# A change to a kernel

A Trainium2 kernel in Tile. Each change is traced through the code before it is run; then its result is given, and at the end why.

## The inputs

From the reference program:

~~~python
D_MODEL = 1024
BATCH = 1
SEQ = 2048
DEPTH = 1
D_MIX = D_MODEL
D_GLA = D_MIX // 2
D_MLA = D_MIX - D_GLA
GLA_HEADS = 4
GLA_DV = D_GLA // GLA_HEADS
GLA_DK = GLA_DV // 2
GLA_QK = GLA_HEADS * GLA_DK
GLA_GATE_RANK = 16
GLA_TAU = 16.0
GLA_CHUNK = 64
MLA_HEADS = 4
MLA_DV = D_MLA // MLA_HEADS
MLA_D_NOPE = 128
MLA_D_ROPE = 64
MLA_Q_RANK = 256
MLA_KV_RANK = 128
ROPE_THETA = 10000.0
Q_BLOCK = 128
RMS_EPS = 1e-6
LN_EPS = 1e-5
DEEPNORM_ALPHA = (2.0 * DEPTH) ** 0.25
DEEPNORM_BETA = (8.0 * DEPTH) ** -0.25
IN_SPLITS = (GLA_QK, GLA_QK, D_GLA, D_GLA, GLA_GATE_RANK, GLA_GATE_RANK,
             MLA_Q_RANK, MLA_KV_RANK, MLA_D_ROPE, D_MLA)
IN_COLS = sum(IN_SPLITS)
kernel_name = "hymba_gla_mla_deepnorm_encoder"
~~~

The reference program's inputs, by name, type and shape:

~~~text
x: float32 [1, 2048, 1024]
positions: int32 [1, 2048]
w_in: float32 [1, 1024, 2528]
gla_wg2_fwd: float32 [1, 16, 256]
gla_bg_fwd: float32 [1, 256]
gla_wg2_bwd: float32 [1, 16, 256]
gla_bg_bwd: float32 [1, 256]
gla_norm_g: float32 [1, 128]
mla_q_norm_g: float32 [1, 256]
mla_w_uq: float32 [1, 256, 768]
mla_kv_norm_g: float32 [1, 128]
mla_w_ukv: float32 [1, 128, 1024]
w_out: float32 [1, 1024, 1024]
ln_g: float32 [1, 1024]
ln_b: float32 [1, 1024]
~~~

## The kernel

This version passes the check below. Parts that the changes do not touch are left out, as marked.

~~~python
import math
from contextlib import ExitStack
import numpy as np
import concourse.bass as bass
import concourse.tile as tile
from concourse import mybir
F32 = mybir.dt.float32
F32R = mybir.dt.float32r
I32 = mybir.dt.int32
AF = mybir.ActivationFunctionType
ALU = mybir.AluOpType
AX = mybir.AxisListType
PSUM = bass.MemoryType.PSUM
DRAM = bass.MemoryType.DRAM
P = 128
S = 2048
D = 1024
NK = D // P
NCH = S // P
H = 4
NA = 1056
W_PIECES = ((2, 2, 2, 2), (2, 2, 2, 2), (2, 2, 2, 2))
A_GROUPS = ((0, 288), (288, 384), (672, 384))
QB = 512
NQB = S // QB
NKT = S // P
KW = P + 4
TAU_INV = 1.0 / 16.0
RMS_EPS = 1e-6
LN_EPS = 1e-5
ALPHA = 2.0 ** 0.25
QK_SCALE = 192.0 ** -0.5
EXP_LN = "natural_log_exp_and_others"
LATE_GATES = (NCH - 1, NCH - 2, 0)
STORE_POOL = (0, 1)
W_POOL = (3, 5)
RND = 1.5 * 2.0 ** 23
PV_MODE = "dpdpndpd"
PV_LAST = {14: "ddpdnddd", 15: "ddddnddd"}
def _trunc(v, bits):
    m, e = math.frexp(v)
    h = math.ldexp(math.floor(m * 2 ** bits), e - bits)
    return h, v - h
class K:
    def __init__(self, tc, ins, out):
        self.tc, self.nc, self.ins, self.out = tc, tc.nc, ins, out
    def hi(self, dst, src, eng="act"):
        nc = self.nc
        if eng == "act":
            return nc.scalar.activation(dst, src, AF.Copy).ins
        else:
            return nc.vector.tensor_copy(dst, src).ins
    def lo(self, dst, src, hi, eng="dve"):
        e = self.nc.vector if eng == "dve" else self.nc.gpsimd
        return e.tensor_tensor(dst, src, hi.bitcast(F32), ALU.subtract).ins
    def after(self, *ins):
        s = ExitStack()
        for i in ins:
            s.enter_context(self.tc.issue_after(i))
        return s
    def mm3(self, out, ah, al, bh, bl, start=True, stop=True):
        mm = self.nc.tensor.matmul
        mm(out, ah, bh, start=start, stop=False)
        mm(out, ah, bl, start=False, stop=False)
        return mm(out, al, bh, start=False, stop=stop).ins
    def rsqrt(self, pool, u, n, name):
        nc = self.nc
        l = pool.tile([P, n], F32, tag=f"rs_l{n}", name=f"{name}_l")
        y = pool.tile([P, n], F32, tag=f"rs_y{n}", name=f"{name}_y")
        t = pool.tile([P, n], F32, tag=f"rs_t{n}", name=f"{name}_t")
        r = pool.tile([P, n], F32, tag=f"rs_r{n}", name=f"{name}_r")
# ... lines 72 to 78 left out
    def load_w(self, pool, stage, src, ncols, tag, k, lo_eng="dve", hi_eng="act", bufs=None):
        wh = pool.tile([P, ncols], F32R, tag=f"{tag}h{k}", name=f"{tag}h{k}")
        wl = pool.tile([P, ncols], F32R, tag=f"{tag}l{k}", name=f"{tag}l{k}")
        st = stage.tile([P, ncols], F32, tag=f"st{ncols}", name=f"{tag}s{k}", bufs=bufs)
        self.nc.sync.dma_start(st, src)
        self.hi(wh, st, hi_eng)
        self.lo(wl, st, wh, lo_eng)
        return wh, wl
    def load_ws(self, pool, srcs, ncols, tag, on_pool=()):
        names = lambda p: [f"{tag}{p}{k}" for k in range(NK)]
        raw = [pool.tile([P, ncols], F32, tag=tag, name=n) for n in names("r")]
        for r, src in zip(raw, srcs):
            self.nc.sync.dma_start(r, src)
        yield
        wh = [pool.tile([P, ncols], F32R, tag=tag, name=n) for n in names("h")]
        W = []
        for k, n in enumerate(names("l")):
            wl = pool.tile([P, ncols], F32R, tag=tag, name=n)
            self.hi(wh[k], raw[k])
            self.lo(wl, raw[k], wh[k], "pool" if k in on_pool else "dve")
            W.append((wh[k], wl))
        yield W
    def load_x(self, c, name, n=1, parts=1):
        xs = []
        for j in range(n):
            xf = self.xfp.tile([P, NK, P], F32, tag="xf", name=f"{name}f{n * c + j}", bufs=2)
            for k in range(0, NK, NK // parts):
                ks = slice(k, k + NK // parts)
                self.nc.sync.dma_start(xf[:, ks], self.ins["xT"][n * c + j][:, ks])
            xs.append(xf)
        return xs
    def split_x(self, pool, xs, c, name, eng="pool", parts=1):
        n = len(xs)
        xh = pool.tile([P, NK, n, P], F32R, tag="xh", name=f"{name}h{c}", bufs=2)
        xl = pool.tile([P, NK, n, P], F32R, tag="xl", name=f"{name}l{c}", bufs=2)
        for j, xf in enumerate(xs):
            for k in range(0, NK, NK // parts):
                ks = slice(k, k + NK // parts)
                self.hi(xh[:, ks, j], xf[:, ks])
                self.lo(xl[:, ks, j], xf[:, ks], xh[:, ks, j], eng)
        return xh, xl
    def run(self):
        tc, nc, ins = self.tc, self.nc, self.ins
        with ExitStack() as top:
            cp = top.enter_context(tc.tile_pool(name="const", bufs=1))
            self.cp = cp
            dp = top.enter_context(tc.tile_pool(name="scr", bufs=1, space=DRAM))
            self.qd_s = [dp.tile([P, H * P], F32, name=f"qd_s{c}") for c in range(NCH)]
            self.oi_s = [dp.tile([P, H * P], F32, name=f"oi_s{c}") for c in range(NCH)]
            self.su_s = [dp.tile([P, H * P], F32, name=f"su_s{c}") for c in range(NCH)]
            self.u_s = [dp.tile([P, H * P], F32, name=f"u_s{c}") for c in range(NCH)]
            self.qa_s = [[dp.tile([P, H, QB], F32, name=f"q{p}_s{b}") for p in "hl"] for b in range(NQB)]
            self.qr_s = [[dp.tile([H, 64, QB], F32, name=f"r{p}_s{b}") for p in "hl"] for b in range(NQB)]
            self.gm_s = [dp.tile([P, H, QB], F32, name=f"gm_s{b}") for b in range(NQB)]
            self.oa_s = [dp.tile([P, H, P], F32, name=f"oa_s{c}") for c in range(NCH)]
            self.rope_s = [dp.tile([P, NCH, n, 32], F32, name=f"rope_s{n}") for n in (1, 2)]
            self.r_s = [dp.tile([1, QB], F32, name=f"r_s{i}") for i in range(NQB * H)]
            self.ob_s = [dp.tile([P, H, QB], F32, name=f"ob_s{b}") for b in range(NQB)]
            ident = cp.tile([P, P], F32, name="ident")
            self.ident = ident
            self.gkv_c = cp.tile([P, 1], F32, name="gkv_c")
            self.gn_c = cp.tile([P, 1], F32, name="gn_c")
            self.cw = cp.tile([P, NCH, 3, H], F32, name="cw")
            psum = ExitStack()
            pspool = lambda n: psum.enter_context(tc.tile_pool(name=n, bufs=2, space=PSUM, reuse_waits="tile"))
            self.gp, self.ip, self.tr = pspool("gp"), pspool("ip"), pspool("tr")
            self.xfp = top.enter_context(tc.tile_pool(name="xfp", bufs=2, reuse_waits="tile"))
            edge = top.enter_context(tc.tile_pool(name="edge", bufs=1, side="right"))
            edge.tile([P, 8], F32, name="edge")
            wgs = ExitStack()
            self.wgp = wgs.enter_context(tc.tile_pool(name="wgp", bufs=1, side="right"))
            self.xab = wgs.enter_context(tc.tile_pool(name="xab", bufs=2, side="right"))
# ... lines 151 to 153 left out
            self.wz = top.enter_context(tc.tile_pool(name="wz", bufs=2 * NK + 1, reuse_waits="tile"))
            bcs = ExitStack()
            self.wm = bcs.enter_context(tc.tile_pool(name="wm", bufs=2 * NK + 1, reuse_waits="tile"))
            self.bc = bcs.enter_context(tc.tile_pool(name="bc", bufs=1, reuse_waits="tile"))
            self.wl = bcs.enter_context(tc.tile_pool(name="wl", bufs=2, reuse_waits="tile"))
            self.late_gates()
            wgs.close()
            rp = top.enter_context(tc.tile_pool(name="res", bufs=1, side="right", reuse_waits="tile"))
            self.ckvT_h = rp.tile([P, NKT, KW], F32R, name="ckvT_h")
            self.ckvT_l = rp.tile([P, NKT, KW], F32R, name="ckvT_l")
            self.kr = rp.tile([P, NKT, KW], F32R, name="krs")
            self.vh = rp.tile([P, NKT, P], F32R, name="vh")
            self.vl = rp.tile([P, NKT, P], F32R, name="vl")
            self.vf = {k: rp.tile([P, P], F32, name=f"vf{k}") for k in range(NKT) if PV_MODE[k // 2] == "n"}
# ... lines 168 to 170 left out
            self.wof = top.enter_context(tc.tile_pool(name="wof", bufs=NK + 1, side="right", reuse_waits="tile"))
            self.attention()
    def setup_q(self, w1, ps):
        nc, ins, bc = self.nc, self.ins, self.bc
        for t, n in ((self.gkv_c, "gkv_col"), (self.gn_c, "gn_col")):
            nc.sync.dma_start(t, ins[n])
        gq = bc.tile([P, 2], F32, name="gq")
        nc.sync.dma_start(gq, ins["gq_col"])
        gkv_b = w1.tile([P, P], F32, tag="ckv", name="gkv_b")
        nc.sync.dma_start(gkv_b, ins["gkv_bc"])
        t1 = w1.tile([P, 2, 512], F32, tag="qa", name="wkr")
# ... lines 182 to 185 left out
        wqT = w1.tile([P, H, 256], F32, tag="gm", name="wqT")
        nc.sync.dma_start(wqT, ins["wqT"])
        nc.vector.tensor_scalar(gq, gq, QK_SCALE, None, ALU.mult)
        yield
        for ct in range(2):
            nc.scalar.activation(wqr[:, ct], wqr[:, ct], AF.Copy, scale=gq[:, ct:ct + 1])
        self.hi(self.wqr_h, wqr)
        self.lo(self.wqr_l, wqr, self.wqr_h, "pool")
        for ct in range(2):
            yield
            pa = ps.tile([P, 512], F32, tag="tr", name=f"pabs{ct}")
            for h in range(H):
                nc.tensor.matmul(pa[:, h * P:(h + 1) * P], wqT[:, h, ct * P:(ct + 1) * P], wkT[:, h], start=True,
                                 stop=True)
            wa = w1.tile([P, H, P], F32, tag="og", name=f"wabs{ct}", bufs=2)
# ... lines 201 to 204 left out
            self.lo(self.wabs_l[:, ct], wa, self.wabs_h[:, ct], "pool")
        yield
    def rope_angles(self, pos_i, pos_f, invf, hpi):
        V = self.nc.vector
        V.tensor_copy(pos_f, pos_i)
        A, n, r2 = self.sin[:, :, 1, :], self.sin[:, :, 0, :], self.cos
        V.tensor_tensor(A, pos_f[:, :, None].to_broadcast([P, NCH, 32]),
                        invf[:, None, :].to_broadcast([P, NCH, 32]), ALU.mult)
        yield
        def nround(mod):
            V.tensor_scalar(n, A, 1.0 / mod, RND, ALU.mult, ALU.add)
            V.tensor_scalar(n, n, RND, None, ALU.subtract)
        def take(dst, c):
            V.scalar_tensor_tensor(dst, n, -c, dst, ALU.mult, ALU.add)
# ... lines 219 to 227 left out
        take(r2, m4)
        yield
        p1, rest = _trunc(twopi, 15)
        p2, p3 = _trunc(rest, 15)
# ... lines 232 to 234 left out
        take(r2, p3)
        yield
        V.tensor_tensor(A, A, r2, ALU.add)
        nround(twopi)
        take(A, p1)
        take(A, p2)
        take(A, p3)
        yield
        V.tensor_scalar(A, A, 3.1415925, -3.1415925, ALU.min, ALU.max)
        V.memset(hpi, math.pi / 2)
        V.scalar_tensor_tensor(r2, A, -1.0, A, ALU.mult, ALU.max)
        yield
    def rope_tiles(self, pool, name):
        self.cos = pool.tile([P, NCH, 32], F32, name=f"cos{name}")
        self.sin = pool.tile([P, NCH, 2, 32], F32, name=f"sin{name}")
    def rope_tables(self, hpi):
        tc, nc, V = self.tc, self.nc, self.nc.vector
        keep = tc.keep_in_program_order
        keep(nc.scalar.activation(self.sin[:, :, 1, :], self.sin[:, :, 1, :], AF.Sin))
        keep(nc.scalar.activation(self.cos, self.cos, AF.Sin, scale=-1.0, bias=hpi))
        keep(nc.scalar.preload_act_table_set(EXP_LN))
        V.tensor_scalar(self.sin[:, :, 0, :], self.sin[:, :, 1, :], -1.0, None, ALU.mult)
        nc.sync.dma_start(self.rope_s[0][:, :, 0], self.cos)
        nc.sync.dma_start(self.rope_s[1], self.sin)
    def sweep_a(self):
        tc, nc, ins, cp = self.tc, self.nc, self.ins, self.cp
        with ExitStack() as ctx:
            wp = ctx.enter_context(tc.tile_pool(name="wa", bufs=1, reuse_waits="tile"))
            xp, ip, tr, gp = self.xab, self.ip, self.tr, self.gp
            wa = [[wp.tile([P, NA], F32R, name=f"wa{p}{k}") for p in "hl"] for k in range(NK)]
            mask = wp.tile([P, P], I32, name="mask")
            rmask = wp.tile([P, H, P], F32, name="rmask")
            wgm = wp.tile([98, 1], F32, name="wgm")
            wg = wp.tile([98, H, P], F32R, name="wg")
            lrs = [wp.tile([P, 98], F32R, name=f"lr{i}") for i in range(2)]
            qbh = [wp.tile([P, H, 2, P], F32R, name=f"qbh{i}") for i in range(1)]
            qbl = [wp.tile([P, H, 2, P], F32R, name=f"qbl{i}") for i in range(1)]
            Sb = wp.tile([P, H, P], F32, name="Sb")
            pos_i = wp.tile([P, NCH], I32, name="pos_i")
            pos_f = wp.tile([P, NCH], F32, name="pos_f")
            invf = wp.tile([P, 32], F32, name="invf")
            hpi = wp.tile([P, 1], F32, name="hpi")
# ... lines 277 to 283 left out
            with tc.tile_pool(name="sta", bufs=1, reuse_waits="tile") as sta:
                xf = self.load_x(NCH - 1, "xa", 1, 2)
                xcur = self.split_x(xp, xf, NCH - 1, "xa", "dve", 2)
                wgf = sta.tile([98, H * P], F32, name="wgf")
                wgh = sta.tile([98, H * P], F32R, name="wgh")
                W, wdone = wa, []
                for g, (c0, n) in enumerate(A_GROUPS):
                    k = 0
                    for m in W_PIECES[g]:
                        st = sta.tile([P, m, n], F32, name=f"was{g}_{k}")
# ... lines 294 to 312 left out
            g1 = ctx.enter_context(tc.tile_pool(name="g1", bufs=1))
# ... lines 314 to 316 left out
            for i in range(NCH + 1):
# ... lines 318 to 339 left out
                for g, (c0, n) in enumerate(A_GROUPS):
                    if i == 0 and g == 2:
                        pt = gp.tile([P, 1024], F32, tag="gp", name=f"ipa{c}_{g}")
                    else:
                        pt = ip.tile([P, 512], F32, tag="ip", name=f"ipa{c}_{g}")
# ... lines 345 to 351 left out
                    if g == 0:
                        lr = lrs[i % 2]
                        with self.after(*(wdone[7][:1] if i == 0 else ())):
                            self.hi(lr[:, 0:32], pt[:, 0:32])
                            self.hi(lr[:, 64:96], pt[:, 0:32])
                            self.lo(lr[:, 32:64], pt[:, 0:32], lr[:, 0:32])
                        q2 = g1.tile([P, H, 2, 64], F32, tag="q2", name=f"q2_{c}", bufs=2)
# ... lines 359 to 361 left out
                    elif g == 1:
                        k2 = g1.tile([P, H, 2, 64], F32, tag="k2", name=f"k2_{c}", bufs=2)
                        self.hi(k2, pt[:, 0:256].rearrange("p (h o d) -> p h o d", h=H, o=1)
                                .to_broadcast([P, H, 2, 64]))
                        VV = g1.tile([P, H, 2, P], F32R, tag="VV", name=f"VV_{c}", bufs=2)
# ... lines 367 to 375 left out
                if 3 <= i < 3 + 5:
                    with self.after(cur["zdone"]):
                        next(rope)
                if i == 8:
                    self.rope_tables(hpi)
# ... lines 381 to 384 left out
    def gate(self, c, xh, xl, pool, wide=False):
        if wide:
            pg = self.gp.tile([P, 2, 512], F32, tag="gp", name=f"ipg{c}")[:, 0]
        else:
            pg = self.ip.tile([P, 512], F32, tag="ip", name=f"ipg{c}")
        for k in range(NK):
            self.mm3(pg, xh[:, k, 0], xl[:, k, 0], self.wgate[k][0], self.wgate[k][1],
                     start=(k == 0), stop=(k == NK - 1))
        u = self.silu(pool, pg, [P, 512], "gs" if pool is not self.wl else "ub", f"{c}")
        self.store(c).dma_start(self.u_s[c], u)
    def store(self, c):
        return self.nc.gpsimd if c in STORE_POOL else self.nc.sync
    def t512(self, d, name, dt=F32, bufs=1):
        return d["g1"].tile([P, H, P], dt, tag=name, name=f"{name}_{d['c']}", bufs=bufs)
    def ga_lrT(self, d):
        nc, c = self.nc, d["c"]
        tp = d["tr"].tile([P, 512], F32, tag="tr", name=f"lrT{c}")
        nc.tensor.transpose(tp[:98, :P], d["lr"].bitcast(F32), self.ident)
        d["lrT"] = d["g1"].tile([98, P], F32R, tag="lrT", name=f"lrTs{c}")
        self.hi(d["lrT"], tp[:98, :P])
    def ga_z(self, d):
        nc, c = self.nc, d["c"]
        V, Ac = nc.vector, nc.scalar
        rmask = d["rmask"]
        z = d["tr"].tile([P, 512], F32, tag="tr", name=f"z{c}")
# ... lines 410 to 422 left out
        cl = d["g1"].tile([P, 3, H], F32, tag="cl", name=f"cl{c}")
# ... lines 424 to 434 left out
    def ga_qk(self, d):
        nc, c = self.nc, d["c"]
        V = nc.vector
        f2 = lambda t: t.rearrange("p h t -> p (h t)")
        qbh, qbl = d["qbh"], d["qbl"]
        qT = d["tr"].tile([P, H, P], F32, tag="tr", name=f"qT{c}")
        for h in range(H):
            nc.tensor.transpose(qT[:, h], d["q2"][:, h].rearrange("p a d -> p (a d)"), self.ident)
        kT = d["tr"].tile([P, H, P], F32, tag="tr", name=f"kT{c}")
# ... lines 444 to 458 left out
    def ga_kt(self, d):
        nc, c = self.nc, d["c"]
        kt = d["tr"].tile([P, H, P], F32, tag="tr", name=f"kt{c}")
        for h in range(H):
            nc.tensor.transpose(kt[:, h], d["kd"][:, h], self.ident)
        kth = self.t512(d, "kth", dt=F32R)
        ktl = self.t512(d, "ktl", dt=F32R)
        self.hi(kth, kt)
        self.lo(ktl, kt, kth)
        d.update(kth=kth, ktl=ktl)
    def ga_intra(self, d):
        nc, c = self.nc, d["c"]
        Ap = d["gp"].tile([P, H, 2, P], F32, tag="gp", name=f"Ap{c}")
# ... lines 472 to 481 left out
    def ga_av(self, d):
        nc, c = self.nc, d["c"]
        mm = nc.tensor.matmul
        Ah, Al, VV = d["Ah"], d["Al"], d["VV"]
        Op = d["gp"].tile([P, H, 2, P], F32, tag="gp", name=f"Op{c}")
        for h in range(H):
            mm(Op[:, h], Ah[:, h], VV[:, h], start=True, stop=False)
            mm(Op[:, h, 0], Al[:, h], VV[:, h, 0], start=False, stop=True)
        oi = self.t512(d, "oi", bufs=2)
        nc.scalar.activation(oi, Op[:, :, 1], AF.Copy)
        nc.vector.tensor_tensor(oi, Op[:, :, 0], oi, ALU.add)
        self.store(c).dma_start(self.oi_s[c], oi.rearrange("p h t -> p (h t)"))
    def ga_state(self, d):
        nc, c = self.nc, d["c"]
        mm, V, G = nc.tensor.matmul, nc.vector, nc.gpsimd
        f2 = lambda t: t.rearrange("p h t -> p (h t)")
        kth, ktl, VV, Sb, cw = d["kth"], d["ktl"], d["VV"], d["Sb"], self.cw[:, c]
        Up = d["gp"].tile([P, H, 2, P], F32, tag="gp", name=f"Up{c}")
# ... lines 500 to 515 left out
    def late_gates(self):
        tc, nc, ins, bc = self.tc, self.nc, self.ins, self.bc
# ... lines 518 to 520 left out
        self.xch = bc.tile([P, NK, 2, P], F32R, name="xch")
        self.xcl = bc.tile([P, NK, 2, P], F32R, name="xcl")
        self.wqr_h = bc.tile([P, 2, 256], F32R, name="wqr_h")
        self.wqr_l = bc.tile([P, 2, 256], F32R, name="wqr_l")
        self.wabs_h = bc.tile([P, 2, H, P], F32R, name="wabs_h")
        self.wabs_l = bc.tile([P, 2, H, P], F32R, name="wabs_l")
        wm = self.load_ws(self.wm, [ins["wB"][k, :, 512:960] for k in range(NK)], 448, "wm")
        wz = self.load_ws(self.wz, [ins["wB"][k, :, 960:1472] for k in range(NK)], 512, "wz", (3,))
        next(wm)
        self.xlate.append(self.split_x(self.xab, self.xraw, NCH - 2, "xb", "dve"))
        next(wz)
        xc = self.load_x(0, "xc", 2)
        self.Wm = next(wm)
        self.gate(NCH - 1, *self.xlate[0], self.wl)
        self.split_c(xc[0], 0, "dve")
        self.gate(NCH - 2, *self.xlate[1], self.wl, True)
        self.split_c(xc[1], 1, "dve")
        self.Wz = next(wz)
    def split_c(self, xf, j, eng="pool"):
        self.hi(self.xch[:, :, j], xf)
        self.lo(self.xcl[:, :, j], xf, self.xch[:, :, j], eng)
    def sweep_c(self):
        tc, nc, ins = self.tc, self.nc, self.ins
        with ExitStack() as ctx:
            w1 = ctx.enter_context(tc.tile_pool(name="wk2", bufs=1, reuse_waits="tile"))
            sm = ctx.enter_context(tc.tile_pool(name="smc", bufs=2, reuse_waits="tile"))
            ip, tr, gp = self.ip, self.tr, self.gp
            Wm, Wz = self.Wm, self.Wz
            NST = NCH // 2
            Sf = w1.tile([64, H, P], F32, name="Sf")
# ... lines 551 to 553 left out
            G = [dict(c=c, Sf=Sf, w1=w1, sm=sm, tr=tr, gp=gp) for c in range(NCH)]
            self.gb_load(G[0])
            with tc.high_priority(300):
                self.gb_prep(G[0])
            setup = self.setup_q(w1, tr)
            next(setup)
            L = None
            for st in range(NST):
                qb, qo = st // 2, (st % 2) * 256
                c0, c1 = 2 * st, 2 * st + 1
                cqT_h = w1.tile([P, 2, 2, P], F32R, tag="cqT_h", name=f"cqT_h{st}")
                cqT_l = w1.tile([P, 2, 2, P], F32R, tag="cqT_l", name=f"cqT_l{st}")
# ... lines 566 to 570 left out
                def lat(j, hooks):
                    c = cur[j]["c"]
                    pm = ip.tile([P, 512], F32, tag="ip", name=f"ipm{c}")
                    for k in range(NK):
                        self.mm3(pm[:, :448], xh[:, k, j], xl[:, k, j], Wm[k][0], Wm[k][1],
                                 start=(k == 0), stop=(k == NK - 1))
                        for f in hooks.get(k, ()):
                            f()
                    self.ml_norm(cur[j], pm)
                def prep1():
                    with self.after(*((L["tdone"][0], L["qdone"]) if L else ())):
                        self.gb_prep(G[c1])
                last = st == NST - 1
# ... lines 584 to 593 left out
                else:
                    for k in (1, 3, 5):
                        zhooks[k] += [lambda: next(setup)]
                self.gb_load(G[c1])
                lat(0, hooks)
# ... lines 599 to 613 left out
                pz = gp.tile([P, H, 256], F32, tag="gp", name=f"pz{st}")
# ... lines 615 to 623 left out
                if st == 0:
                    split(xs[0], 0, "dve")
                gm = self.silu(w1, pz, [P, H, 256], "gm", f"{st}")
                nc.sync.dma_start(self.gm_s[qb][:, :, qo:qo + 256], gm)
                if last:
                    self.absorb(cur[1])
# ... lines 630 to 638 left out
                L = cur[1]
    def absorb(self, d):
        nc, st, w1 = self.nc, d["st"], d["w1"]
        qb, qo = st // 2, (st % 2) * 256
        pq = self.gp.tile([P, H, 256], F32, tag="gp", name=f"pq{st}")
# ... lines 644 to 649 left out
        qh = w1.tile([P, H, 256], F32R, tag="qa", name=f"qah{st}", bufs=1)
        ql = w1.tile([P, H, 256], F32R, tag="gm", name=f"qal{st}", bufs=1)
# ... lines 652 to 655 left out
    def store_qr(self, d):
        st = d["st"]
        qb, qo = st // 2, (st % 2) * 256
        for t, dst in zip(d["qrT"], self.qr_s[qb]):
            for pr in range(2):
                self.nc.sync.dma_start(
                    dst[2 * pr:2 * pr + 2, :, qo:qo + 256].rearrange("h d t -> (h d) t"),
                    t[:, pr].rearrange("p a t -> p (a t)").bitcast(F32))
    def silu(self, pool, g, shape, tag, name):
        nc = self.nc
        t = pool.tile(shape, F32, tag=tag, name=f"{tag}{name}", bufs=2 if tag == "ub" else 1)
        nc.scalar.activation(t, g, AF.Exp, scale=-1.0)
        nc.scalar.activation(t, t, AF.Ln, bias=1.0)
        nc.scalar.activation(t, t, AF.Exp, scale=-1.0)
        nc.vector.tensor_tensor(t, g, t, ALU.mult)
        return t
    def gb_load(self, d):
        nc, c = self.nc, d["c"]
        f2 = lambda t: t.rearrange("p h t -> p (h t)")
        SU = self.wl.tile([P, H, P], F32, tag="SU", name=f"SU{c}")
        nc.sync.dma_start(f2(SU), self.su_s[c])
        qd = self.wl.tile([P, H, P], F32, tag="qdb", name=f"qdb{c}")
        nc.sync.dma_start(f2(qd), self.qd_s[c])
        oi = self.wl.tile([P, H, P], F32, tag="oib", name=f"oib{c}")
        nc.sync.dma_start(f2(oi), self.oi_s[c])
        u = self.wl.tile([P, H, P], F32, tag="ub", name=f"ub{c}")
        nc.sync.dma_start(f2(u), self.u_s[c])
        d.update(SU=SU, qd=qd, oi=oi, u=f2(u))
    def gb_prep(self, d):
        nc, c, w1, Sf, SU, qd = self.nc, d["c"], d["w1"], d["Sf"], d["SU"], d["qd"]
        V, G = nc.vector, nc.gpsimd
        cw = self.cw[0:64, c]
        M = w1.tile([64, H, P], F32, tag="Mb", name=f"Mb{c}")
# ... lines 689 to 692 left out
        qh = w1.tile([P, H, P], F32R, tag="qhb", name=f"qhb{c}")
        ql = w1.tile([P, H, P], F32R, tag="qlb", name=f"qlb{c}")
        self.hi(qh, qd)
        self.lo(ql, qd, qh)
        MM = w1.tile([P, H, 2, P], F32R, tag="MMb", name=f"MMb{c}")
# ... lines 698 to 701 left out
    def gb_inter(self, d):
        nc, c, qh, ql, MM, oi = self.nc, d["c"], d["qh"], d["ql"], d["MM"], d["oi"]
        mm, V = nc.tensor.matmul, nc.vector
        Op = d["gp"].tile([P, H, 2, P], F32, tag="gp", name=f"Ob{c}")
# ... lines 706 to 710 left out
        d["og"] = sq = d["w1"].tile([P, H, P], F32, tag="og", name=f"og{c}", bufs=2)
        nc.scalar.activation(sq, oi, AF.Square)
        ss = d["sm"].tile([P, H], F32, tag="ss", name=f"ss{c}")
        V.tensor_reduce(ss, sq, AX.X, ALU.add)
        V.tensor_scalar(ss, ss, 1.0 / P, RMS_EPS, ALU.mult, ALU.add)
        d["r"] = self.rsqrt(d["sm"], ss, H, f"rg{c}")
    def gb_norm(self, d):
        nc, c, r, oi, og = self.nc, d["c"], d["r"], d["oi"], d["og"]
        u3 = d["u"].rearrange("p (h d) -> p h d", h=H)
        for h in range(H):
            nc.vector.scalar_tensor_tensor(og[:, h], oi[:, h], r[:, h:h + 1], u3[:, h], ALU.mult, ALU.mult)
    def gb_out(self, d):
        nc, c = self.nc, d["c"]
        ot = d["tr"].tile([P, H, P], F32, tag="tr", name=f"ot{c}")
        for h in range(H):
            nc.tensor.transpose(ot[:, h], d["og"][:, h], self.ident)
        oT = d["w1"].tile([P, H, P], F32, tag="oT", name=f"oT{c}", bufs=1)
        nc.scalar.activation(oT, ot, AF.Copy, scale=self.gn_c[:, 0:1])
        nc.sync.dma_start(self.oa_s[c], oT)
    def ml_norm(self, d, pm):
        nc, c, w1, sm = self.nc, d["c"], d["w1"], d["sm"]
        V, Ac = nc.vector, nc.scalar
        sq = w1.tile([P, 256], F32, tag="sqm", name=f"sqm{c}")
        ss = sm.tile([P, 2], F32, tag="ssm", name=f"ssm{c}")
        Ac.activation(sq, pm[:, 0:256], AF.Square, accum_out=ss[:, 0:1])
        Ac.activation(sq[:, 0:P], pm[:, 256:384], AF.Square, accum_out=ss[:, 1:2])
        V.tensor_scalar(ss[:, 0:1], ss[:, 0:1], 1.0 / 256, RMS_EPS, ALU.mult, ALU.add)
        V.tensor_scalar(ss[:, 1:2], ss[:, 1:2], 1.0 / 128, RMS_EPS, ALU.mult, ALU.add)
        r = self.rsqrt(sm, ss, 2, f"rm{c}")
        cq = w1.tile([P, 256], F32, tag="cq", name=f"cq{c}")
        Ac.activation(cq, pm[:, 0:256], AF.Copy, scale=r[:, 0:1])
        ckv = self.vf[c] if c in self.vf else w1.tile([P, P], F32, tag="ckv", name=f"ckv{c}")
        Ac.activation(ckv, pm[:, 256:384], AF.Copy, scale=r[:, 1:2])
        kr = w1.tile([P, 1, 64], F32, tag="krf", name=f"krf{c}")
        self.rope(kr, pm[:, 384:448].rearrange("p (h d) -> p h d", h=1), c, 1, w1)
        krs = w1.tile([P, 2, 64], F32R, tag="krs", name=f"krs{c}")
        act = self.hi(krs[:, 0], kr[:, 0])
        d["ndone"] = act, self.lo(krs[:, 1], kr[:, 0], krs[:, 0])
        if c not in self.vf:
            self.hi(self.vh[:, c], ckv)
            self.lo(self.vl[:, c], ckv, self.vh[:, c])
        d.update(cq=cq, ckv=ckv, krs=krs)
    def ml_T(self, d):
        nc, c, j = self.nc, d["c"], d["j"]
        tp = d["tr"].tile([P, 4, P], F32, tag="tr", name=f"tm{c}")
        nc.tensor.transpose(tp[:, 0], d["cq"][:, 0:P], self.ident)
        nc.tensor.transpose(tp[:, 1], d["cq"][:, P:2 * P], self.ident)
        nc.tensor.transpose(tp[:, 2], d["ckv"], self.ident)
        nc.tensor.transpose(tp[:, 3], d["krs"].rearrange("p a d -> p (a d)").bitcast(F32), self.ident)
        self.hi(d["cqT_h"][:, :, j], tp[:, 0:2])
        self.lo(d["cqT_l"][:, :, j], tp[:, 0:2], d["cqT_h"][:, :, j])
        self.hi(self.ckvT_h[:, c, :P], tp[:, 2])
        dve = self.lo(self.ckvT_l[:, c, :P], tp[:, 2], self.ckvT_h[:, c, :P])
        d["tdone"] = self.hi(self.kr[:, c, :P], tp[:, 3]), dve
    def ml_q(self, d):
        c, j, w1 = d["c"], d["j"], d["w1"]
        pq = d["tr"].tile([P, 512], F32, tag="tr", name=f"pqr{c}")
        for ct in range(2):
            self.mm3(pq[:, :256], d["cqT_h"][:, ct, j], d["cqT_l"][:, ct, j], self.wqr_h[:, ct], self.wqr_l[:, ct],
                     start=(ct == 0), stop=(ct == 1))
        qr = w1.tile([P, H, 64], F32, tag="qrf", name=f"qrf{c}")
        with self.tc.high_priority(300):
            d["qdone"] = self.rope(qr, pq[:, :256].rearrange("p (h d) -> p h d", h=H), c, H, w1)
        d["qr"] = qr
    def ml_qT(self, d):
        nc, c, j = self.nc, d["c"], d["j"]
        tq = d["tr"].tile([P, 4, P], F32, tag="tr", name=f"tq{c}")
        for pr in range(2):
            nc.tensor.transpose(tq[:, pr], d["qr"][:, 2 * pr:2 * pr + 2].rearrange("p h d -> p (h d)"), self.ident)
        if j == 0:
            d["qrT"] += [d["w1"].tile([P, 2, 2, P], F32R, tag=f"qrT{p}", name=f"qrT{p}{d['st']}") for p in "hl"]
        self.hi(d["qrT"][0][:, :, j], tq[:, 0:2])
        self.lo(d["qrT"][1][:, :, j], tq[:, 0:2], d["qrT"][0][:, :, j])
    def rope(self, dst, src, c, n, pool):
        V = self.nc.vector
        t = pool.tile([P, n, 2, 32], F32, tag=f"rope{n}", name=f"rope{n}_{c}")
        s4 = src.rearrange("p h (a d) -> p h a d", a=2)
        d4 = dst.rearrange("p h (a d) -> p h a d", a=2)
        cos = self.cos[:, c, None, :].to_broadcast([P, 2 * n, 32])
        V.tensor_tensor(dst.rearrange("p h (a d) -> p (h a) d", a=2),
                        src.rearrange("p h (a d) -> p (h a) d", a=2), cos, ALU.mult)
        sin = self.sin[:, c]
        for a in range(2):
            V.tensor_tensor(t[:, :, a], s4[:, :, 1 - a], sin[:, None, a].to_broadcast([P, n, 32]), ALU.mult)
        return V.tensor_tensor(d4, d4, t, ALU.add).ins
    def attention(self):
        tc, nc = self.tc, self.nc
        mm = nc.tensor.matmul
        V, G, Ac = nc.vector, nc.gpsimd, nc.scalar
        LEAD = 3
        NP = NKT // 2
        with ExitStack() as ctx:
            qp = self.wz
            sp = ctx.enter_context(tc.tile_pool(name="sp", bufs=NP + LEAD + 1, reuse_waits="tile"))
            bp = ctx.enter_context(tc.tile_pool(name="bp", bufs=2, reuse_waits="tile"))
            pM = ctx.enter_context(tc.tile_pool(name="pM", bufs=1, space=PSUM, reuse_waits="tile"))
            pO = ctx.enter_context(tc.tile_pool(name="pO", bufs=2, space=PSUM, reuse_waits="tile"))
            pX = ctx.enter_context(tc.tile_pool(name="pX", bufs=1, space=PSUM, reuse_waits="tile"))
            pS = ctx.enter_context(tc.tile_pool(name="pS", bufs=2, space=PSUM, reuse_waits="tile"))
            blocks = [(h, b) for b in range(NQB) for h in range(H)]
            stt = {}
            def fetch(i):
                h, b = blocks[i]
                q = []
                for p, src in zip("hl", self.qa_s[b]):
                    q.append(qp.tile([P, QB], F32R, tag="wz", name=f"q{p}{i}"))
                    nc.sync.dma_start(q[-1].bitcast(F32), src[:, h])
                for p, src in zip("hl", self.qr_s[b]):
                    q.append(qp.tile([P, QB], F32R, tag="wz", name=f"r{p}{i}"))
                    for r in (slice(0, 64), slice(64, 128)):
                        nc.sync.dma_start(q[-1][r].bitcast(F32), src[h])
                stt[i] = dict(q=q, s=[None] * NP)
            def s_pair(i, j):
                d = stt[i]
                qh, ql, rh, rl = d["q"]
                ps = pS.tile([P, 2, QB], F32, tag="pS", name=f"pS{i}_{j}")
                for e in range(2):
                    kh, kl, kr = (t[:, 2 * j + e, :P] for t in (self.ckvT_h, self.ckvT_l, self.kr))
                    mm(ps[:, e], kh, qh, start=True, stop=False)
                    mm(ps[:, e], kh, ql, start=False, stop=False)
                    mm(ps[:, e], kl, qh, start=False, stop=False)
                    mm(ps[:, e], kr, rh, start=False, stop=False)
                    self.smi = mm(ps[:, e], kr, rl, start=False, stop=True).ins
                s = sp.tile([P, 2, QB], F32, tag="s", name=f"s{i}_{j}")
                d["copy"] = self.cpi = Ac.activation(s, ps, AF.Copy).ins
                src = s if i == 0 else ps
                if j > 0:
                    if j == 1:
                        d["rm"] = self.xfp.tile([P, 2, QB], F32, tag="xf", name=f"rm{i}")
                    self.mxi = V.tensor_tensor(d["rm"], src, d["s"][0] if j == 1 else d["rm"], ALU.max).ins
                d["s"][j] = s
                if j == NP - 1:
                    rm = d["rm"]
                    V.tensor_tensor(rm[:, 0], rm[:, 0], rm[:, 1], ALU.max)
            def max_cols(i, behind):
                d = stt[i]
                x = pX.tile([P, 4, P], F32, tag="x", name=f"mx{i}")
                with self.after(*behind):
                    for e in range(4):
                        nc.tensor.transpose(x[:, e], d["rm"][:, 0, e * P:(e + 1) * P], self.ident)
                d["mc"] = bp.tile([P, 4], F32, tag="mc", name=f"mc{i}")
                V.tensor_reduce(d["mc"], x, AX.X, ALU.max)
            def max_rows(i, behind):
                d = stt[i]
                d["mb"] = mb = pM.tile([P, QB], F32, tag="mb", name=f"mb{i}")
                with self.after(*behind):
                    for e in range(4):
                        nc.tensor.transpose(mb[:, e * P:(e + 1) * P], d["mc"][:, e:e + 1].to_broadcast([P, P]),
                                            self.ident)
            def pv_pair(i, j):
                d = stt[i]
                s = d["s"][j]
                V.tensor_tensor(s, s, d["mb"][:, None, :].to_broadcast([P, 2, QB]), ALU.subtract)
                Ac.activation(s, s, AF.Exp)
                mode = PV_LAST.get(i, PV_MODE)[j]
                if mode != "n":
                    ph = bp.tile([P, 2, QB], F32R, tag="ph", name=f"ph{i}_{j}")
                    pl = bp.tile([P, 2, QB], F32R, tag="pl", name=f"pl{i}_{j}")
                    d["act"] = self.hi(ph, s)
                    lo = self.lo(pl, s, ph, "pool" if mode == "p" else "dve")
                if j == 0:
                    d["acc"] = bp.tile([P, 2, QB], F32, tag="acc", name=f"acc{i}")
                    d["o"] = pO.tile([P, QB], F32, tag="o", name=f"o{i}")
                    d["s0"] = s
                else:
                    with self.after(*([lo] if mode == "p" else [])):
                        d["pool"] = G.tensor_tensor(d["acc"], d["s0"] if j == 1 else d["acc"], s, ALU.add).ins
                if j == NP - 1:
                    fin = finish(i)
                    next(fin)
                for e in range(2):
                    kt = 2 * j + e
                    if mode == "n":
                        l = mm(d["o"], self.vf[kt], s[:, e], start=(kt == 0), stop=(kt == NKT - 1)).ins
                    else:
                        l = self.mm3(d["o"], self.vh[:, kt], self.vl[:, kt], ph[:, e], pl[:, e],
                                     start=(kt == 0), stop=(kt == NKT - 1))
                self.pvi = l
                if j == NP - 1:
                    self.pv_end = d["act"], d["pool"]
                    for dt in FIN:
                        todo[NP * i + j + dt] = fin
                elif NP * i + j in todo:
                    next(todo.pop(NP * i + j))
            def finish(i):
                h, b = blocks[i]
                d = stt.pop(i)
                acc = d["acc"]
                G.tensor_tensor(acc[:, 0], acc[:, 0], acc[:, 1], ALU.add)
                yield
                oh = bp.tile([P, QB], F32R, tag="ofh", name=f"ofh{i}", bufs=1)
                ol = bp.tile([P, QB], F32R, tag="ofl", name=f"ofl{i}", bufs=1)
                with self.after(self.cpi):
                    self.hi(oh, d["o"])
                self.lo(ol, d["o"], oh)
                x = pX.tile([P, 4, P], F32, tag="x", name=f"sx{i}")
                with self.after(self.pvi):
                    for e in range(4):
                        nc.tensor.transpose(x[:, e], acc[:, 0, e * P:(e + 1) * P], self.ident)
                rc = bp.tile([P, 4], F32, tag="rc", name=f"rc{i}")
                V.tensor_reduce(rc, x, AX.X, ALU.add)
                V.reciprocal(rc, rc)
                nc.sync.dma_start(self.r_s[i].rearrange("o (e p) -> p (o e)", p=P), rc)
                gm = bp.tile([P, QB], F32, tag="gm", name=f"gma{i}", bufs=1)
                nc.sync.dma_start(gm, self.gm_s[b][:, h])
                rb = bp.tile([P, QB], F32, tag="rb", name=f"rb{i}", bufs=1)
                nc.sync.dma_start(rb, self.r_s[i].to_broadcast([P, QB]))
                yield
                y = pX.tile([P, QB], F32, tag="x", name=f"y{i}")
                hs = slice(h * P, (h + 1) * P)
                with self.after(self.pvi, self.mxi):
                    self.mm3(y, wv_h[:, hs], wv_l[:, hs], oh, ol)
                    V.tensor_tensor(gm, gm, rb, ALU.mult)
                V.tensor_tensor(gm, y, gm, ALU.mult)
                nc.sync.dma_start(self.ob_s[b][:, h], gm)
                yield
            nb = len(blocks)
            todo, FIN = {}, (1, 7)
            wo = self.wo = []
            fetch(0)
            fetch(1)
            wv = bp.tile([P, H * P], F32, tag="ofh", name="wvf", bufs=1)
            nc.sync.dma_start(wv, self.ins["wv"])
            wv_h = bp.tile([P, H * P], F32R, name="wv_h", bufs=1)
            wv_l = bp.tile([P, H * P], F32R, name="wv_l", bufs=1)
            Ac.activation(wv, wv, AF.Copy, scale=self.gkv_c[:, 0:1])
            self.hi(wv_h, wv)
            self.lo(wv_l, wv, wv_h, "pool")
            for t in range(nb * NP + NP + LEAD):
                i, j = divmod(t, NP)
                if i < nb:
                    if j == 4 and 1 <= i <= NK:
                        wo.append(self.wof.tile([P, D], F32, tag="wo", name=f"wof{i - 1}"))
                        nc.sync.dma_start(wo[-1], self.ins["wO"][i - 1])
                    s_pair(i, j)
                    if j == 1 and i > 0:
                        max_rows(i - 1, [self.smi])
                    if j == 4 and i + 2 < nb:
                        fetch(i + 2)
                t2 = t - NP - LEAD
                w = t - nb * NP
                if w == 3 - NP:
                    op = OutProj(self, ctx, qp, bp, sp, pS, pO)
                    first = [op.load(0)]
                elif w == 0:
                    first.append(op.load(1))
                if w >= 0 and w < NK:
                    op.split(w)
                if t2 >= 0:
                    pv_pair(*divmod(t2, NP))
                if j == 0 and 0 < i <= nb:
                    max_cols(i - 1, [self.pvi] if t2 >= 0 else [])
                    if i == nb:
                        max_rows(i - 1, [])
                if w >= 1 and w <= NK:
                    for o in first:
                        op.part(o, w - 1)
            closing = [todo[t2] for t2 in sorted(todo)]
            next(closing[0])
            for o in first:
                op.load_res(o)
            for o in first:
                op.residual(o, 0)
                op.residual(o, 1)
                op.finish(o)
            with self.after(*self.pv_end):
                nxt = op.load(2)
            op.load_res(nxt)
            for c in range(2, NCH):
                o = nxt
                if c < NCH - 1:
                    with self.after(*self.pv_end):
                        nxt = op.load(c + 1)
                    op.load_res(nxt)
                op.product(o)
                op.finish(o)
                if c == 4:
                    next(closing[1])
class OutProj:
    def __init__(self, kern, ctx, qp, bp, sp, ps, ps2):
        self.k, self.nc, self.qp, self.bp, self.sp, self.ps, self.ps2 = kern, kern.nc, qp, bp, sp, ps, ps2
        self.sm = ctx.enter_context(kern.tc.tile_pool(name="smo", bufs=2, reuse_waits="tile"))
        self.W = []
        self.ln = None
    def slot(self, name, dt=F32):
        return self.sp.tile([P, 2, 512], dt, tag="s", name=name)
    def split(self, k):
        kern = self.k
        wf = kern.wo[k]
        wh = self.slot(f"woh{k}", F32R).rearrange("p a d -> p (a d)")
        kern.hi(wh, wf)
        wl = kern.wof.tile([P, D], F32R, tag="wo", name=f"wol{k}")
        kern.lo(wl, wf, wh, "pool" if k in W_POOL else "dve")
        self.W.append((wh, wl))
    def load(self, c):
        kern, nc = self.k, self.nc
        of = kern.xfp.tile([P, 2, 4, P], F32, tag="xf", name=f"of{c}")
        nc.sync.dma_start(of[:, 0], kern.oa_s[c])
        nc.sync.dma_start(of[:, 1], kern.ob_s[c // 4][:, :, (c % 4) * P:(c % 4 + 1) * P])
        oh, ol = [], []
        for j in range(2):
            oh.append(self.qp.tile([P, 4, P], F32R, tag="wz", name=f"oh{c}_{j}"))
            ol.append(self.qp.tile([P, 4, P], F32R, tag="wz", name=f"ol{c}_{j}"))
            kern.hi(oh[j], of[:, j])
            kern.lo(ol[j], of[:, j], oh[j], "pool")
        return dict(c=c, oh=oh, ol=ol)
    def load_res(self, o):
        c = o["c"]
        o["xr"] = self.bp.tile([P, 2, 512], F32, tag="pl", name=f"xr{c}")
        self.nc.sync.dma_start(o["xr"], self.k.ins["x"][c * P:(c + 1) * P].rearrange("p (a d) -> p a d", a=2))
    def part(self, o, k, ns=(0, 1)):
        wh, wl = self.W[k]
        if "ps" not in o:
            ps = self.ps.tile([P, 2, 512], F32, tag="pS", name=f"po{o['c']}")
            o["ps"] = [ps[:, 0], ps[:, 1]]
        for n in ns:
            self.k.mm3(o["ps"][n], o["oh"][k // 4][:, k % 4], o["ol"][k // 4][:, k % 4], wh[:, n * 512:(n + 1) * 512],
                       wl[:, n * 512:(n + 1) * 512], start=(k == 0), stop=(k == NK - 1))
    def product(self, o):
        o["ps"] = [self.ps2.tile([P, 512], F32, tag="o", name=f"pn{o['c']}"),
                   self.ps.tile([P, 2, 512], F32, tag="pS", name=f"po{o['c']}")[:, 0]]
        for n in range(2):
            for k in range(NK):
                self.part(o, k, (n,))
            self.residual(o, n)
    def residual(self, o, n):
        nc, c = self.nc, o["c"]
        if n == 0:
            o["rr"] = self.bp.tile([P, 2, 512], F32, tag="acc", name=f"rr{c}")
            o["bn"] = self.sm.tile([P, 2, 6], F32, tag="bn", name=f"bn{c}")
        rr = o["rr"][:, n]
        nc.vector.scalar_tensor_tensor(rr, o["xr"][:, n], ALPHA, o["ps"][n], ALU.mult, ALU.add)
        nc.vector.bn_stats(o["bn"][:, n], rr)
    def finish(self, o):
        kern, nc, sm = self.k, self.nc, self.sm
        V, Ac = nc.vector, nc.scalar
        c, rr = o["c"], o["rr"]
        if self.ln is None:
            self.ln = [self.slot(n) for n in ("lng", "lnb")]
            for t, n in zip(self.ln, ("ln_g", "ln_b")):
                nc.sync.dma_start(t, kern.ins[n].rearrange("p (a d) -> p a d", a=2))
        mv = sm.tile([P, 2], F32, tag="mv", name=f"mv{c}")
        u = sm.tile([P, 1], F32, tag="u", name=f"u{c}")
        V.bn_aggr(mv, o["bn"])
        V.tensor_scalar(u, mv[:, 1:2], LN_EPS, None, ALU.add)
        for n in range(2):
            V.scalar_tensor_tensor(rr[:, n], rr[:, n], mv[:, 0:1], self.ln[0][:, n], ALU.subtract, ALU.mult)
        rs = kern.rsqrt(sm, u, 1, f"ln{c}")
        for n in range(2):
            V.scalar_tensor_tensor(rr[:, n], rr[:, n], rs, self.ln[1][:, n], ALU.mult, ALU.add)
            nc.sync.dma_start(kern.out[c * P:(c + 1) * P, n * 512:(n + 1) * 512], rr[:, n])
def layouts(inputs):
    g = {k: np.asarray(v) for k, v in inputs.items()}
    x = g["x"][0]
    w = g["w_in"][0]
    cols = np.cumsum([0, 256, 256, 512, 512, 16, 16, 256, 128, 64, 512])
    q, k, v, gate, lrf, lrb, cq, ckv, kr, mg = (slice(cols[i], cols[i + 1]) for i in range(10))
    cat = lambda *s: np.concatenate([w[:, t] for t in s], axis=1)
    a = {}
    a["x"] = x
    a["xT"] = x.reshape(NCH, P, NK, P).transpose(0, 3, 2, 1)
    a["wA"] = cat(lrf, lrb, q, k, v).reshape(NK, P, NA)
    a["wB"] = cat(gate, cq, ckv, kr, mg).reshape(NK, P, 1472)
    a["wO"] = g["w_out"][0].reshape(NK, P, D)
    wg = np.zeros((32, H, 2, 64), np.float32)
    wg[0:16, :, 0] = g["gla_wg2_fwd"][0].reshape(16, H, 64)
    wg[16:32, :, 1] = g["gla_wg2_bwd"][0].reshape(16, H, 64)
    bg = np.stack([g["gla_bg_fwd"][0].reshape(H, 64), g["gla_bg_bwd"][0].reshape(H, 64)], axis=1)
    wg, bg = wg.reshape(32, H * P), bg.reshape(1, H * P)
    a["wg"] = np.concatenate([wg, wg, wg, bg, bg], axis=0)
    wgm = np.zeros((98, 1), np.float32)
    wgm[64:96] = -1.0
    wgm[97] = -1.0
    a["wgm"] = wgm
    a["gn_col"] = g["gla_norm_g"][0].reshape(P, 1)
    a["gq_col"] = g["mla_q_norm_g"][0].reshape(2, P).T
    gkv = g["mla_kv_norm_g"][0]
    a["gkv_col"] = gkv.reshape(P, 1)
    a["gkv_bc"] = np.broadcast_to(gkv[None, :], (P, P))
    uq = g["mla_w_uq"][0].reshape(256, H, 192)
    a["wqT"] = uq[:, :, :128].transpose(2, 1, 0)
    a["wqr"] = uq[:, :, 128:].reshape(2, P, 256).transpose(1, 0, 2)
    ukv = g["mla_w_ukv"][0].reshape(128, H, 256)
    a["wkT"] = ukv[:, :, :128].transpose(2, 1, 0)
    a["wv"] = ukv[:, :, 128:].reshape(P, H * P)
    a["pos"] = g["positions"].reshape(NCH, P).T
# ... lines 1097 to 1107 left out
def build(nc, arrays):
    aps = {n: nc.dram_tensor(f"{n}_dram", t.shape, mybir.dt.from_np(t.dtype), kind="ExternalInput").ap()
           for n, t in arrays.items()}
    out = nc.dram_tensor("out_dram", (S, D), F32, kind="ExternalOutput").ap()
    with tile.TileContext(nc) as tc:
        K(tc, aps, out).run()
def kernel(**inputs):
    import concourse.bacc as bacc
    from concourse.bass_utils import run_bass_kernel_spmd
    nc = bacc.Bacc("TRN2", target_bir_lowering=False, num_devices=1)
    arrays = layouts(inputs)
    build(nc, arrays)
    r = run_bass_kernel_spmd(nc, [{f"{n}_dram": t for n, t in arrays.items()}], core_ids=[0])
    return r.results[0]["out_dram"].reshape(1, S, D)
~~~

## The check

Each version is built for the chip and then run in the instruction-level simulator with its race detector on. The run must end, and the outputs must be finite and agree with the reference within bounds. A version can fail by a data race, a semaphore race, a deadlock, NaN or inf, wrong values, a read of memory that it has not written, or a refusal by the build. The simulator fills memory that was never written with NaN and refuses most reads of bytes that still belong to an earlier tile. Tile gives a tile its slot at its first write; tiles of one tag take their slots in the order in which the code first writes them, while other ready work may be reordered; a deadlock over slots is found when the kernel is built.

## Change 1, to the kernel above

~~~diff
--- before.py
+++ after.py
@@ -841,7 +841,7 @@
                 d["s"][j] = s
                 if j == NP - 1:
                     rm = d["rm"]
-                    V.tensor_tensor(rm[:, 0], rm[:, 0], rm[:, 1], ALU.max)
+                    self.half = V.tensor_tensor(rm[:, 0], rm[:, 0], rm[:, 1], ALU.max).ins
             def max_cols(i, behind):
                 d = stt[i]
                 x = pX.tile([P, 4, P], F32, tag="x", name=f"mx{i}")
@@ -849,7 +849,7 @@
                     for e in range(4):
                         nc.tensor.transpose(x[:, e], d["rm"][:, 0, e * P:(e + 1) * P], self.ident)
                 d["mc"] = bp.tile([P, 4], F32, tag="mc", name=f"mc{i}")
-                V.tensor_reduce(d["mc"], x, AX.X, ALU.max)
+                self.mci = V.tensor_reduce(d["mc"], x, AX.X, ALU.max).ins
             def max_rows(i, behind):
                 d = stt[i]
                 d["mb"] = mb = pM.tile([P, QB], F32, tag="mb", name=f"mb{i}")
@@ -891,7 +891,8 @@
                     for dt in FIN:
                         todo[NP * i + j + dt] = fin
                 elif NP * i + j in todo:
-                    next(todo.pop(NP * i + j))
+                    self.fin = todo.pop(NP * i + j)
+                    next(self.fin)
             def finish(i):
                 h, b = blocks[i]
                 d = stt.pop(i)
@@ -916,16 +917,18 @@
                 rb = bp.tile([P, QB], F32, tag="rb", name=f"rb{i}", bufs=1)
                 nc.sync.dma_start(rb, self.r_s[i].to_broadcast([P, QB]))
                 yield
-                y = pX.tile([P, QB], F32, tag="x", name=f"y{i}")
+                y = pM.tile([P, QB], F32, tag="mb", name=f"y{i}")
                 hs = slice(h * P, (h + 1) * P)
-                with self.after(self.pvi, self.mxi):
+                with self.after(self.pvi, self.half):
                     self.mm3(y, wv_h[:, hs], wv_l[:, hs], oh, ol)
                     V.tensor_tensor(gm, gm, rb, ALU.mult)
-                V.tensor_tensor(gm, y, gm, ALU.mult)
+                yield
+                with self.after(self.mci):
+                    V.tensor_tensor(gm, y, gm, ALU.mult)
                 nc.sync.dma_start(self.ob_s[b][:, h], gm)
                 yield
             nb = len(blocks)
-            todo, FIN = {}, (1, 7)
+            todo, FIN = {}, (1, 6)
             wo = self.wo = []
             fetch(0)
             fetch(1)
@@ -960,6 +963,8 @@
                     pv_pair(*divmod(t2, NP))
                 if j == 0 and 0 < i <= nb:
                     max_cols(i - 1, [self.pvi] if t2 >= 0 else [])
+                    if i > 2:
+                        next(self.fin)
                     if i == nb:
                         max_rows(i - 1, [])
                 if w >= 1 and w <= NK:
@@ -985,6 +990,7 @@
                 op.product(o)
                 op.finish(o)
                 if c == 4:
+                    next(closing[1])
                     next(closing[1])
 class OutProj:
     def __init__(self, kern, ctx, qp, bp, sp, ps, ps2):
~~~

### Trace

1. Hunks in order.
 - s_pair: keeps the last VectorE max of a block as `self.half`.
 - max_cols: keeps its VectorE reduce as `self.mci`.
 - pv_pair: the generator popped from `todo` is kept in `self.fin` and then advanced.
 - finish: `y` moves from `pX` tag "x" to `pM` tag "mb" (one slot, one bank). The order edge becomes `self.half`. A new `yield` sits between the matmuls and the final multiply, which gets an edge on `self.mci`.
 - FIN changes from (1, 7) to (1, 6).
 - Main loop: after max_cols, `if i > 2: next(self.fin)`.
 - Closing: one more `next(closing[1])` at c == 4.

2. New names. `self.half` is first set at t = 7 by s_pair(0, 7). `self.mci` is first set at t = 8 by max_cols(0). `self.fin` is first set when `todo` holds key 8, at t2 = 8, t = 19. The first reader of `self.half` is finish(0)'s third part, at t2 = 13, t = 24, and the first `next(self.fin)` in the loop is also at t = 24. Every name exists before its use, and `.ins` gives the instruction as elsewhere.

3. PSUM space. `pM` holds [P, 512] F32, 2 KiB, one bank. `y` is the same [P, QB] F32, so the slot does not grow: pM 1, pO 2, pX 1, pS 2 × 4 KiB = 4 banks, 8 in all. The multiply `V.tensor_tensor(gm, y, gm, ALU.mult)` has one PSUM input and one SBUF input, as before, within the Trainium skill's limit of one PSUM tensor input to a VectorE instruction.

4. Does the shared "mb" slot lock up? For block i, mb(i+1) is first written at t = 8i+17, y(i) at t = 8i+24, mb(i+2) at t = 8i+25. So y(i) needs mb(i+1) released, and mb(i+1) is read by the subtracts of pv_pair(i+1, 0..7), the last two written at t = 8i+25 and 8i+26, after y in the code. Those subtracts take `s` and mb(i+1), and neither waits for y(i) or for its multiply. They may be placed ahead of the waiting matmuls, just as mb(k+1), coded at t = 8k+17, already must wait for pv_pair(k, 6) and (k, 7).

5. Edges around that. y's matmuls follow `self.pvi`, which at that point is pv_pair(i+1, 5), set just before the `elif`. `gm * rb` follows `self.half` of block i+2, from t = 8i+23. The final multiply follows `self.mci`, max_cols(i+2), issued in the same trip t = 8i+24. max_cols(i+2) uses pX, whose earlier holder sx(i) was consumed by the reduce into `rc`. None of these needs mb(i+2), so no cycle shows: subtracts, y, multiply, then mb(i+2).

6. Does each generator get all its advances? finish(i) has four yields now: the pool add; the second part with `ofh` and the reciprocal; y's matmuls; the multiply with the store `nc.sync.dma_start(self.ob_s[b][:, h], gm)`. The first is taken in pv_pair(i, 7). The second comes at t2 = 8i+8. The third is at t2 = 8i+13, t = 8i+24 = 8(i+3). The fourth must come from the loop's `next(self.fin)`.

7. First trip, block 0: t = 24 gives i = 3, j = 0. pv_pair(1, 5) pops key 13 and takes the third part; then max_cols(2); `i > 2` holds and `next(self.fin)` takes the fourth part of the same generator. Correct.

8. Middle trip, block 6: third part at t = 72, i = 9, j = 0. pv_pair(7, 5) pops key 61, then max_cols(8), then the fourth part. Correct. Block 13: third part at t2 = 117, t = 128, i = 16. The guard `j == 0 and 0 < i <= nb` admits 16, so max_cols(15), then the fourth part of finish(13), then max_rows(15). Correct.

9. Block 14: third part at t2 = 8·14+13 = 125, t = 136. The loop runs to t = 128+8+3−1 = 138, so t = 136 is run, and i, j = 17, 0. pv_pair(15, 5) pops key 125, sets `self.fin` to finish(14) and issues y(14)'s matmuls. The guard `0 < i <= nb` is then false with i = 17 and nb = 16. The added `next(self.fin)` stands inside that guard, so it is skipped.

10. Could anything later advance finish(14)? t = 137 and 138 have j = 1 and 2, and the guard needs j == 0; the keys 126 and 127 are not in `todo`. Key 125 has been popped. After the loop `todo` holds finish(15)'s keys 128 and 133 only, because pv_pair(15, 7) at t2 = 127 adds them. So `closing` is finish(15) twice. `next(closing[0])` takes its second part; the two calls at c == 4 take its third and fourth. No line advances finish(14) again.

11. Consequence. `blocks` is ordered by b then h, so block 14 is h = 2, b = 3. Its multiply and its store into `self.ob_s[3][:, 2]` are never issued. That store is the only writer of those DRAM bytes: the tile is a scratch tile from `dp`, and only finish writes `ob_s`.

12. The readers: OutProj.load issues `nc.sync.dma_start(of[:, 1], kern.ob_s[c // 4][:, :, (c % 4) * P:(c % 4 + 1) * P])`. For c = 12 to 15, c // 4 = 3 and all four heads are read, head 2 included. load(12) is issued while c = 11 is handled. It therefore reads never-written DRAM, 512 bytes per partition in that head. Those NaN bytes would go through `kern.hi`, the matmuls and bn_stats into output rows 1536 to 2047.

13. Remaining places. y(14) has no reader, so it is released after its matmuls, and y(15) can take the slot. gma(14) likewise is released after `gm * rb`. The end of the kernel therefore neither hangs nor overlaps tiles. Blocks 12, 13 and 15 do store to ob_s[3].

14. Weighing. The slot order of step 4 closes on the printed code, while the lost advance of block 14 holds on every schedule. The forecast is a read of never-written scratch DRAM by load(12); NaN in the last four output row blocks is the same fault seen later, and could be what is reported instead.

Verdict before the run: it reads memory that it has not written, or goes out of bounds (chance of passing: 3 in 100).

### Result

The version produced NaN or inf.

~~~text
NonfiniteError: ob_s3_181 has 16384 nan elements, 25%
~~~

## Trying a fix

Steps 9 to 12 found it. The 16384 NaN elements are head 2 of load(12)'s read of `ob_s[3]`: 128 × 128 of its 65536 elements, hence 25%. The repair must give finish(14) its fourth advance, here at t = 136, where i is 17 and j is 0.

~~~diff
--- before.py
+++ after.py
@@ -968,4 +968,6 @@
                     if i == nb:
                         max_rows(i - 1, [])
+                elif j == 0 and i > nb:
+                    next(self.fin)
                 if w >= 1 and w <= NK:
                     for o in first:
~~~

The new branch runs only at t = 136, after pv_pair(15, 5) sets `self.fin` to finish(14), so head 2 is stored before load(12) is issued. The generator stops at its last yield. y(14) now holds `mb` until its multiply, which waits for max_cols(15), already issued; y(15) comes later. Space is unchanged. Some risk remains at the end, in a slot wait or a fault that the NaN hid, but the earlier blocks follow the same pattern. Chance of passing: 92 in 100.

The patched version passed the check.

The run confirms that block 14's missing fourth advance was the fault; the patched version was not run on a chip. The patch cures it, because the last multiply and store are now issued. It adds no order edge and gives up nothing of the change. That load(12) made the failing read is likely: the message names no reader, and loads 13 to 15 read slices of the same size. A `next(self.fin)` placed directly after the loop could also serve.

## Why change 1 failed

A generator runs the code behind a `yield` only when it is advanced again, so a new `yield` needs a further call for every block. The call that the change added stands under `if j == 0 and 0 < i <= nb`, which leaves out the drain trip of block 14, and the closing calls belong to block 15. Before the change the multiply and store sat in the same advance as the matmuls, so no second call was needed.

A chip would be harmed: the code leaves head 2 of rows 1536 to 2047 unwritten, whatever bytes the DRAM holds (not run).

The trace in hindsight. The cause was reached; the kind of failure was not. Step 9 decided it, and steps 10 to 12 followed the lost store to its readers. The read of never-written scratch DRAM that step 14 forecast is what the message points to; the verdict was wrong only in the kind, because the run reported that read as NaN, in `ob_s3` itself. The alternative which that step had kept, NaN in the last four output row blocks, was right in kind but not in place. The formulas of steps 4 and 5 fail for the last blocks: mb(15) is first written at t = 128 through the `if i == nb` branch, not at t = 129, and for blocks 14 and 15 there is no block i+2, so `self.half` and `self.mci` are those of block 15. Step 6 is false for block 15 where it says that the fourth advance must come from the loop's `next(self.fin)`: that block takes its second, third and fourth advances from the closing calls, as step 10 has it. The failing version ran as a program, which settles step 4's doubt about a build-time slot deadlock on "mb". Step 13's claim that the end does not hang was not shown by that run. The patched version did reach its end, but there y(14) has a reader.

To carry over. When a generator gains a yield, count the advances of every block, the last ones above all, and check that each loop guard around an added `next` still holds in the drain trips where an advance is due, or that another call makes that advance.
